# A change to a kernel

A Trainium2 kernel in raw Bass. Each change is traced through the code before it is run; then its result is given, and at the end why.

## The inputs

From the reference program:

~~~python
D_MODEL = 1024
BATCH = 1
SEQ = 256
DEPTH = 2
CTX_LEN = 256
GRID_W = 64
N_MOD = 9
D_FF = 2816
NORM_EPS = 1e-6
RWKV_HEAD = 64
D_RWKV = 3 * D_MODEL // 4
RWKV_HEADS = D_RWKV // RWKV_HEAD
DECAY_RANK = 64
ICLR_RANK = 64
GATE_RANK = 128
DECAY_SCALE = 0.606531
GN_EPS = 64e-5
D_FOURIER = D_MODEL // 4
FOURIER_GROUPS = 4
FOURIER_GROUP = D_FOURIER // FOURIER_GROUPS
D_A_IN = 3 * D_RWKV + DECAY_RANK + ICLR_RANK + GATE_RANK
D_EVEN_IN = D_A_IN + D_FOURIER
D_MIX_EVEN = D_RWKV + D_FOURIER
D_CONV = 3 * D_MODEL // 4
CONV_WIDTH = 31
POOL_WIDTHS = (2, 4, 8, 16)
D_POOL = D_MODEL // 4
POOL_GROUP = D_POOL // len(POOL_WIDTHS)
D_ODD_IN = 2 * D_CONV + D_POOL
D_MIX_ODD = D_CONV + D_POOL
HEAD_DIM = 64
ATTN_GROUPS = ((128, 1), (512, 4), (2048, 16))
N_GROUPS = len(ATTN_GROUPS)
HEADS_PER_GROUP = 6
N_ATTN_HEADS = N_GROUPS * HEADS_PER_GROUP
ATTN_WIDTH = N_ATTN_HEADS * HEAD_DIM
ATTN_OUT_WIDTH = HEADS_PER_GROUP * HEAD_DIM
NUM_BUCKETS = 32
MAX_DISTANCE = 2048
def setup_inputs(seed=0):
    out = dict(first_inputs(seed))
    for name, value in second_inputs(seed + 1).items():
        if name != "x":
            out[name + "_2"] = value
    return out
def setup_inputs(seed=0):
    import zlib
    import numpy as np
    out = dict(_drawn_inputs(seed))
    spreads = {}
    factors = {'ctx': 3.959,
     'c_ctx': 5.756,
     'e_k_k': 7.526,
     'e_gn_w': 7.342,
     'e_gn_b': 28.0,
     'o_conv_b': 8.0,
     'o_cnorm_g': 6.131,
     'o_pool_scale': 4.365,
     'rel_bias_2': 8.0,
     'b_in_2': 8.0}
    for name, (base, spread) in spreads.items():
        noise = np.random.default_rng([zlib.crc32(name.encode()), seed]).standard_normal(out[name].shape)
        drawn = base * np.exp(spread * noise) if base else spread * noise
        out[name] = __import__('jax').numpy.asarray(drawn.astype(out[name].dtype))
    for name, factor in factors.items():
        out[name] = (out[name] * factor).astype(out[name].dtype)
    return out
~~~

## The kernel

This version passes the check below. Parts that the changes do not touch are left out, as marked.

~~~python
from contextlib import ExitStack, contextmanager
import numpy as np
import concourse.bass as bass
from concourse import mybir
F32 = mybir.dt.float32
ALU = mybir.AluOpType
ACT = mybir.ActivationFunctionType
AX_X = mybir.AxisListType.X
P = 128
D = 1024
KD = D // P
SEQ = 256
# ... lines 13 to 21 left out
LAT = SEQ // P
# ... lines 23 to 37 left out
ADA_SHIFT = ADA_FIRST // 2
# ... lines 39 to 90 left out
    def step(self, name):
        engine = name.split(".")[0]
        assert name not in self.found, name
        self.count[engine] = self.count.get(engine, 0) + 1
        self.found[name] = [self.count[engine], 0]
        if engine in self.open:
            self.open[engine].append(name)
        return self.sems[engine], 1
    def past(self, name, i=0):
        if self.known is None:
            return self.sems[name.split(".")[0]], 1
        at, per = self.known[name]
        return self.sems[name.split(".")[0]], (at + per * i if per else at)
# ... lines 104 to 125 left out
        self.half = j % st.per_group
        self.item = g + (RING // st.per_group) * i
def program(nc, A, known):
    S = Steps(known)
    step, past = S.step, S.past
    with ExitStack() as ctx:
# ... lines 132 to 143 left out
        blk = sb("blk", P)
        ident = sb("ident", P)
# ... lines 146 to 151 left out
        ps = ctx.enter_context(nc.psum_tensor("ps", [P, 8, 512], F32))
        cursor = [0]
        def take(*shape):
            n = int(np.prod(shape))
            ap = arena[:, cursor[0]:cursor[0] + n]
            cursor[0] += n
            assert cursor[0] <= arena_floats, (cursor[0], shape)
            letters = "abcde"[:len(shape)]
            if len(shape) > 1:
                ap = ap.rearrange(f"p ({' '.join(letters)}) -> p {' '.join(letters)}",
                                  **dict(zip(letters[1:], shape[1:])))
            return ap
        def V(name, k=0, n=1):
            at = VEC[name][0]
            if isinstance(k, int):
                return vec[:, at + k:at + k + n]
            return vec[:, bass.ds(k + at, n)]
# ... lines 169 to 208 left out
        def slots_flat(name):
            st = ST[name]
            for j in range(st.slots):
# ... lines 212 to 216 left out
                s.opens, s.half = j % st.per_group == 0, j % st.per_group
                s.closes = s.half == st.per_group - 1
# ... lines 219 to 221 left out
        def pairs_of(s, name):
            return (4, 0) if name.endswith("_gu") else (min(4, 11 - 4 * s.half), 4 * s.half)
# ... lines 224 to 230 left out
        def squares_of(name):
            return (y[:, 0:2], 1) if name == "n1" else (squares.unsqueeze(1), 2)
# ... lines 233 to 271 left out
        four = take(LAT, 2, 2 * P)
# ... lines 273 to 280 left out
        am = take(2, 2, 4, 64)
        sig, rate = take(2, 512), take(2, 512)
        cum, cum2, p_inv = take(4, P), take(4, P), take(4, P)
# ... lines 284 to 289 stand in the diff
            .rearrange("p q (h c t) -> p q h c t", h=2, c=4)
        v_tok = h[:, 1, 0:4, :].rearrange("p (q x) t -> p q (x t)", q=2).rearrange("p q (c t) -> p q c t", c=4)
        y_tok = h[:, 1, 4:8, :].rearrange("p (q d) (c t) -> p q d c t", q=2, c=2)
        x_sb = z_f.rearrange("p a b -> p (a b)").rearrange("p (h c t) -> p h c t", h=2, c=4)
        spare = [z_a[:, n, SEQ:2 * SEQ] for n in (0, 1, 2, 3, 4, 5, 19)] + [take(SEQ) for _ in range(5)]
        y_ch, gn_cen, gn_sq, gn_std, kdsum, bonus = spare[0:6]
        bon_v, g_sb = spare[6:9], spare[9:12]
        kkr, kd = sg[:, 0], sg[:, 1]
# ... lines 298 to 361 left out
        y_a = h[:, 1, 0:6, :].rearrange("p a b -> p (a b)")[:, 0:3 * SEQ].rearrange("p (a b) -> p a b", a=3)
        rope = h[:, 1, 6:8, :]
# ... lines 364 to 369 stand in the diff
            return 5 if name == "n2" else 4
        def norm_sums(t):
            return 3 if t else 6
# ... lines 373 to 380 left out
        LEVELS = 6
        ORDER = ((2, 3, 0, 1), (3, 2, 1, 0))
        FIRST, SECOND = slice(0, 64), slice(64, P)
        def unit(u):
            return 0 <= u < UNITS
        def sides(u):
            return (FIRST, SECOND) if u % 2 == 0 else (SECOND, FIRST)
        def readout_of(p):
            t = KR - 1 if p == UNITS + 1 else (p - 4) // 2 if p % 2 == 0 else -1
            return t if 0 <= t < KR else None
# ... lines 391 to 401 left out
        def ada_turn(pair):
            return (pair if pair < ADA_SHIFT else pair - ADA_SHIFT) // ADA_RING
# ... lines 404 to 425 left out
        def _(pool):
            pool.dma_start(cond.rearrange("p a b -> p (a b)"), A["cond"].to_broadcast([P, 2 * D])).then_inc(cond_in, 16)
# ... lines 428 to 447 left out
            def level_of(u, lev):
                mask = level_mask[:, u % 2, lev].unsqueeze(1).to_broadcast([P, 8, 64])
# ... lines 450 to 497 left out
            for l in range(2):
                if l:
                    pool.wait_ge(psum_free, released("g_r0"))
                pool.dma_start(brow, A["brow"][l:l + 1, :].to_broadcast([P, 3328])).then_inc(brow_in, 16)
                pool.wait_ge(psum_free, released(f"out{l}"))
        @block.tensor
        def _(pe):
# ... lines 505 to 581 left out
            def seven(name, src, normed, behind):
                for s, stage in seven_slots(name):
# ... lines 584 to 588 left out
                    early, late = slice(0, P), slice(P, SEQ)
# ... lines 590 to 624 left out
            for j in range(KD):
                if j % 2 == 0:
                    pe.wait_ge(shift_landed[j // 2], 16)
                for half in range(2):
                    last = mm(ps[0:2, 6 + half, :], cond_k[:, j], ada_shifts[:, j // 2, j % 2, 512 * half:512 * half + 512],
# ... lines 630 to 632 left out
            for k in range(KD):
                last = mm(ps[:, 5, 2 * k:2 * k + 2], shift_rows[0:2, k * P:(k + 1) * P], ident[0:2, 0:2], start=True, stop=True)
# ... lines 635 to 664 left out
            linear("f1_0_down", lambda k: hid[:, k], 512, kts=11, tiles=1, behind=sums_behind("n1", 2),
                   half_ready=lambda half: f"dve.f1_0_hidden{half}")
            def key_norm(t):
# ... lines 668 to 674 stand in the diff
                if s.l == 9:
                    key_norm(0)
                for m in range(2):
                    both = 2 * E_IN_PAIRS[s.l] + m in BOTH_TILES
                    for k in range(KD):
                        if s.l == 0 and m == 0:
                            pe.wait_ge(*past(f"act.n1_y{k}"))
                        out = seg2(2 * s.par + m) if both else ps[:, 2 * s.par + m, 0:SEQ]
# ... lines 683 to 688 stand in the diff
                        last = mm(ps[:, 1 + c, ct * 256:(ct + 1) * 256], z_f[:, ct, c * P:(c + 1) * P], dft_c,
                                  start=True, stop=True)
                    last.then_inc(*step(f"pe.four_c{c}"))
            def fourier_tokens():
                pe.wait_ge(*past(f"act.four_c{LAT - 1}"))
# ... lines 694 to 698 left out
                                  start=(k == 0), stop=(k == 3))
                last.then_inc(*step("pe.four_t"))
# ... lines 701 to 707 stand in the diff
                q = u % 2
                if u == 0 and lev == 1:
# ... lines 710 to 712 left out
                for hd in range(2):
                    for c in range(4):
                        for rows in (FIRST, SECOND):
                            last = mm(ps[rows, 0, at(hd, c)], am[rows, lev % 2, hd, c], tri[rows, q, hd, c],
                                      start=True, stop=True)
                last.then_inc(*step(f"pe.x{u}_{lev}"))
            def level_t(u, lev):
# ... lines 720 to 724 left out
                for hd in range(2):
                    for c in range(4):
                        for rows in (sides(u)[:1] if lev == LEVELS - 1 else (FIRST, SECOND)):
                            last = mm(ps[rows, 0, at(hd, c)], tri_t[rows, q, hd, c], x_sb[rows, hd, c],
                                      start=True, stop=True)
                last.then_inc(*step(f"pe.t{u}_{lev}"))
                for hd in range(2):
                    for c in range(4):
                        for rows in (FIRST, SECOND):
                            last = mm(ps[rows, 1, at(hd, c)], x_sb[rows, hd, c], tri_t[rows, q, hd, c],
# ... lines 735 to 752 left out
            def part(lo, hi=None):
                return ps[:, 2, lo:lo + P if hi is None else hi]
            def chunk_rhs(u, j):
                t, d, g = u // 2, u % 2, u % 3
                c = ORDER[d][j]
                half = [slice(64 * hd, 64 * hd + 64) for hd in range(2)]
# ... lines 759 to 764 left out
                elif j - 1 < LAT:
# ... lines 766 to 768 left out
                for hd in range(2):
                    k0 = k_lat[:, g, hd, c, 0] if c < LAT else k_mix[:, g, hd, 0, c - LAT]
                    last = mm(ps[:, 2, half[hd]], k0, v_tok[:, t % 2, c, half[hd]], start=(hd == 0), stop=False,
                              skip_group_check=True)
                if j < 3:
                    last = mm(ps[:, 2, 256:384], k_tok[:, g, c], v_tok[:, t % 2, c], start=False, stop=False,
                              skip_group_check=True)
                    if j:
                        mm(ps[:, 2, 256:384], ident[:], state, start=False, stop=False, skip_group_check=True)
                if j >= LAT:
                    for hd in range(2):
                        mm(ps[:, 2, 384 + 64 * hd:448 + 64 * hd], k_lat[:, g, hd, c, 1], v_tok[:, t % 2, c, half[hd]],
# ... lines 781 to 785 left out
            def chunk_u(u, j):
# ... lines 787 to 793 left out
                for hd in range(2):
                    half = slice(64 * hd, 64 * hd + 64)
                    last = mm(ps[:, 2, P + 64 * hd:P + 64 * hd + 64], t_inv[:, d, hd, c], rhs[:, half],
                              start=False, stop=True, skip_group_check=True)
                last.then_inc(*step(f"pe.u{u}_{j}"))
            def chunk_y(u, j):
# ... lines 800 to 804 left out
                if j >= LAT:
                    for hd in range(2):
                        half = slice(64 * hd, 64 * hd + 64)
                        last = mm(ps[:, 2, 384 + 64 * hd:448 + 64 * hd], k_mix[:, g, hd, 1, c], nu_sb[:, half],
# ... lines 809 to 821 left out
            def values_tok(t):
                pe.wait_ge(*past(f"act.sig{t}"))
                for c in range(4):
                    last = nc.tensor.transpose(ps[:, 4, c * P:(c + 1) * P], z_a[:, 12 + t, c * P:(c + 1) * P], ident[:])
                last.then_inc(*step(f"pe.v_tok{t}"))
            def keys_tok(u):
# ... lines 828 to 830 left out
                for c in range(4):
                    last = nc.tensor.transpose(ps[:, 3, c * P:(c + 1) * P], bt[:, c * P:(c + 1) * P], ident[:])
# ... lines 833 to 836 left out
                for c in range(4):
                    last = nc.tensor.transpose(ps[:, 4, c * P:(c + 1) * P], kt_[:, c * P:(c + 1) * P], ident[:])
                last.then_inc(*step(f"pe.k_tok{u}"))
            def strict(u):
# ... lines 841 to 843 left out
                if u % 2:
                    t = readout_of(u - 1)
                    if t is not None:
                        pe.wait_ge(*past(f"dve.gn_cen{t}"))
                        pe.wait_ge(*past(f"act.gn_std{t}"))
                for c in range(4):
                    for i, own in enumerate((FIRST, SECOND)):
                        tok = slice(c * P + 64 * i, c * P + 64 * i + 64)
                        for hd, rows in enumerate((FIRST, SECOND)):
                            mm(ps[own, 5 + 2 * hd, 64 * c:64 * c + 64], bt[rows, tok], kr[rows, g, c, own],
                               start=True, stop=True)
                for c in range(4):
                    tok = slice(c * P + lo.start, c * P + lo.stop)
                    for hd, rows in enumerate((FIRST, SECOND)):
                        last = mm(ps[lo, 5 + 2 * hd, 256 + 64 * c:320 + 64 * c], bt[rows, tok], kr[rows, g, c, hi],
                                  start=True, stop=True)
                last.then_inc(*step(f"pe.strict{u}"))
            def key_products(u):
                g = u % 3
                if u % 2:
# ... lines 864 to 869 stand in the diff
                    tok = slice(c * P, (c + 1) * P)
                    for hd, rows in enumerate((FIRST, SECOND)):
                        last = mm(ps[:, (6, 3)[hd], 256 * c:256 * c + 256].rearrange("p (a t) -> p a t", a=2),
                                  kt_[rows, tok], kr[rows, g, c:c + 5:4, :], start=True, stop=True)
                last.then_inc(*step(f"pe.k_lat{u}"))
                for c in range(LAT):
                    for hd, rows in enumerate((FIRST, SECOND)):
                        mm(ps[:, 4 + hd, c * P:(c + 1) * P], kt_[rows, (LAT + c) * P:(LAT + c + 1) * P], kr[rows, g, LAT + c],
                           start=True, stop=True)
                for c in range(LAT):
                    for hd, rows in enumerate((FIRST, SECOND)):
                        last = mm(ps[:, 4 + hd, 256 + c * P:256 + (c + 1) * P], bt[rows, c * P:(c + 1) * P],
                                  kr[rows, g, 4 + c], start=True, stop=True)
                last.then_inc(*step(f"pe.k_mix{u}"))
            def first_level(u):
                pe.wait_ge(*past(f"pool.am{u}_0"))
                pe.wait_ge(*past(f"act.n_own{u}"))
                for hd in range(2):
                    for c in range(4):
                        for rows in (FIRST, SECOND):
                            last = mm(ps[rows, 7, at(hd, c)], am[rows, 0, hd, c], eye64[rows], start=True, stop=True)
                last.then_inc(*step(f"pe.x{u}_0"))
            def readout(t):
# ... lines 893 to 895 left out
                for c in range(LAT):
                    for d in range(2):
                        last = mm(ps[:, 6, c * P:(c + 1) * P], y_tok[:, t % 2, d, c], ident[:], start=(d == 0), stop=(d == 1))
                last.then_inc(*step(f"pe.y_ch{t}"))
            def readout_mean(t):
                pe.wait_ge(*past(f"act.y_ch{t}"))
# ... lines 902 to 908 stand in the diff
                mm(ps[:, 4, 0:SEQ], blk[:], bonus, start=True, stop=True).then_inc(*step(f"pe.coef{t}"))
            def between(p, n):
                chunk_step(p - 1, n - 1)
                u, t = p + 1, readout_of(p)
                if t is not None:
                    if n == 1:
                        readout(t)
                    elif n == 3:
# ... lines 917 to 922 stand in the diff
                        if u == 0:
                            fourier_columns()
                    elif n == 2 and u:
                        key_norm(u // 2)
                    elif n == 3:
# ... lines 928 to 933 stand in the diff
                        strict(u)
                    elif n == 11:
# ... lines 936 to 1031 left out
            for l in range(2):
                normed = "n6" if l == 0 else "ln01"
                def projected(s, name, numbers):
                    base, _ = stage_of(name)
                    sums = projection_sums(s, name)
                    early, late = slice(0, P), slice(P, SEQ)
# ... lines 1038 to 1059 left out
                def scores(n):
                    hd, qt = QT[n]
                    rows = slice((hd % 2) * 64, (hd % 2) * 64 + 64)
# ... lines 1063 to 1175 left out
                for s, name in joined_slots(l):
# ... lines 1177 to 1187 left out
                    for number in (1, 2, 5, 7, 6, 3, 4):
# ... lines 1189 to 1198 left out
                        if s.closes and number == 6:
                            last.then_inc(*step(f"pe.{s.key}_6"))
# ... lines 1201 to 1207 left out
        def _(act):
# ... lines 1209 to 1214 left out
            def norm(name, segs, l, idx, final=False):
                act.wait_ge(*past(f"pe.{name}_sum"))
                f(rs[:, 0:segs], seg2(norm_bank(name))[:, 0:segs], ACT.Sqrt, bias=V("eps6"), scale=1.0 / D) \
                    .then_inc(*step(f"act.{name}_std"))
                for k in range(KD):
# ... lines 1220 to 1226 left out
                    else:
                        for sgm in range(segs):
                            last = f(y[:, sgm, k], y[:, sgm, k], ACT.Identity,
                                     bias=mod[:, l, 3 * idx, k, sgm:sgm + 1])
                    last.then_inc(*step(f"act.{name}_y{k}"))
            def seven(name, normed=None):
                for s, stage in seven_slots(name):
                    if stage.endswith("_gu"):
                        act.wait_ge(slots_used, s.n + 1)
                    elif s.closes:
                        act.wait_ge(*past(f"pe.{s.key}_6"))
# ... lines 1238 to 1246 left out
            for n, mat in enumerate((ones, blk, ident)):
# ... lines 1248 to 1251 left out
            f(cond_k[:].rearrange("p a b -> p (a b)"), V("cond", 0, 2 * KD), ACT.Silu).then_inc(*step("act.cond_k"))
# ... lines 1253 to 1271 left out
            def fourier_copies():
                for c in range(LAT):
# ... lines 1274 to 1279 left out
            def key_square(t):
                act.wait_ge(*past(f"dve.kkr{t}"))
                f(kk, kkr, ACT.Square).then_inc(*step(f"act.kk_sq{t}"))
            def x_copy(u, lev):
                act.wait_ge(*past(f"pe.x{u}_{lev}"))
                rows = slice(0, P) if lev < LEVELS else sides(u)[1]
                f(flat(x_sb)[rows], ps[rows, 0, :], ACT.Copy).then_inc(*step(f"act.x{u}_{lev}"))
# ... lines 1287 to 1290 left out
            def decays(t):
                for n in (0, 2):
                    act.wait_ge(*past(f"pe.up{t}_{n}"))
                    dst, name = ((sig, "w0"), (rate, "a0"))[n // 2]
                    last = f(dst[:, 0], ps[:, 3 + n, :], ACT.Sigmoid, bias=V(name, t))
                last.then_inc(*step(f"act.sig_first{t}"))
            def decays_back(t):
                for n in (1, 3):
                    act.wait_ge(*past(f"pe.up{t}_{n}"))
                    dst, name = ((sig, "w0"), (rate, "a0"))[n // 2]
                    last = f(dst[:, 1], ps[:, 3 + n, :], ACT.Sigmoid, bias=V(name, t + 6))
                last.then_inc(*step(f"act.sig{t}"))
            def gate_values(t):
                act.wait_ge(*past(f"pe.up{t}"))
                f(g_sb[t % 3], ps[:, 7, 0:SEQ], ACT.Copy).then_inc(*step(f"act.g{t}"))
                act.wait_ge(*past(f"pe.v_tok{t}"))
# ... lines 1307 to 1313 stand in the diff
                if unit(u - 1):
                    act.wait_ge(*past(f"pe.k_mix{u - 1}"))
                own, ex, sign = (cum_f, cum2_f, -DS) if d == 0 else (cum2_f, cum_f, DS)
                f(mid[:, 1], mid[:, 0] if d == 0 else cum[:, :, P - 1], ACT.Exp, scale=-DS)
                f(p_inv_f, own, ACT.Exp, scale=-sign).then_inc(*step(f"act.exp_mid{u}"))
                act.wait_ge(*past(f"act.exp_mid{u}"))
                f(ex, ex, ACT.Exp, scale=sign)
                f(own, own, ACT.Exp, scale=sign).then_inc(*step(f"act.exp{u}"))
# ... lines 1322 to 1324 left out
                    last = f(dst[:, u % 3].rearrange("p c t -> p (c t)"), ps[:, bank, :], ACT.Copy)
                last.then_inc(*step(f"act.k_tok{u}"))
# ... lines 1327 to 1332 stand in the diff
                act.wait_ge(*past(f"dve.tt{u}_{LEVELS - 1}"))
                for rows in (FIRST, SECOND):
                    last = f(t_inv[rows, u % 2, :, :, rows].rearrange("p h c t -> p (h c) t"),
                             tri_t[rows, u % 2].rearrange("p h c t -> p (h c) t"), ACT.Copy)
                last.then_inc(*step(f"act.t_own{u}"))
            def fill(p, n):
                u, t = p + 1, readout_of(p)
                if t is not None:
# ... lines 1341 to 1343 left out
                    elif n == 3:
                        act.wait_ge(*past(f"dve.gn_cen{t}"))
# ... lines 1346 to 1352 stand in the diff
                        decays(u // 2)
                    elif n == 2:
# ... lines 1355 to 1412 left out
            for n in range(CONV_PE):
                k = CONV_DVE + n
                act.wait_ge(*past(f"pe.conv{n}"))
                f(u_acc[:, k], ps[:, CONV_BANKS[n], 0:SEQ], ACT.Identity, bias=V("conv_b", k)) \
                    .then_inc(*step(f"act.conv{k}"))
                f(u_sq[:, k], ps[:, CONV_BANKS[n], 0:SEQ], ACT.Square, bias=V("conv_b", k)).then_inc(*step(f"act.cn_sq{k}"))
# ... lines 1419 to 1421 left out
            f(rs[:, 0], ps[:, 4, 0:SEQ], ACT.Sqrt, bias=V("eps6"), scale=1.0 / RW).then_inc(*step("act.cn_std"))
# ... lines 1423 to 1433 left out
            act.dma_start(A["scratch"], dist_bias[0:18].unsqueeze(1).to_broadcast([18, P, 512])).then_inc(bias_out, 16)
            for l in range(2):
                def soften(n):
# ... lines 1437 to 1440 left out
                    f(view, view, ACT.Exp, bias=a_nm[:, n % 2:n % 2 + 1], accum_out=a_l[:, n % 2:n % 2 + 1]) \
# ... lines 1442 to 1447 left out
                def values_copy(n):
                    hd, qt = QT[n]
                    act.wait_ge(*past(f"pe.ya{l}_{n}"))
                    rows = slice((hd % 2) * 64, (hd % 2) * 64 + 64)
                    f(y_a[rows, hd // 2, qt * P:(qt + 1) * P], ps[rows, 7, n % 2 * P:(n % 2 + 1) * P], ACT.Copy) \
                        .then_inc(*step(f"act.ya{l}_{n}"))
                def first_product(s, name):
                    act.wait_ge(slots_used, s.n + 1)
                    f(projection_quads(s, name)[:, 3], quarters_bank(s)[:, 0], ACT.Identity, bias=V("b_in", bias_at(s, name))) \
# ... lines 1457 to 1474 left out
                for i in range(HALVES + 1):
# ... lines 1476 to 1478 left out
                    if i and i % 2 == 0:
# ... lines 1480 to 1483 left out
                        else:
                            pair = gates[:, 2 * at - 16:2 * at - 14]
                            f(pair, pair, ACT.Sigmoid).then_inc(*step(f"act.gate{l}_{at - 8}"))
# ... lines 1487 to 1495 left out
                    if h_v is not None:
                        act.wait_ge(*past(f"pe.ovar{l}_{h_v}"))
                        f(o_rs, ps[:, 7, SEQ:2 * SEQ], ACT.Sqrt, bias=V("eps5"), scale=1.0 / 512).then_inc(*step(f"act.ostd{l}_{h_v}"))
                def layer_norm(name, which):
# ... lines 1500 to 1503 left out
                    f(rs[:, 0], ps[:, 5, 0:SEQ], ACT.Sqrt, bias=V("eps5"), scale=1.0 / D).then_inc(*step(f"act.{name}_std"))
# ... lines 1505 to 1508 left out
                for s, name in joined_slots(l):
                    if s.closes:
                        act.wait_ge(*past(f"pe.{s.key}_6"))
# ... lines 1512 to 1517 left out
        def _(v):
            tt, ts, stt = nc.vector.tensor_tensor, nc.vector.tensor_scalar, nc.vector.scalar_tensor_tensor
# ... lines 1520 to 1525 left out
            def norm(name, segs, gains, behind_first=None, meanwhile=None):
# ... lines 1527 to 1529 left out
                nc.vector.reciprocal(rs[:, 0:segs], rs[:, 0:segs]).then_inc(*step(f"dve.{name}_rstd"))
# ... lines 1531 to 1581 left out
            def joined_tiles(s, used, closing, between=(), quad=None):
# ... lines 1583 to 1597 left out
                tt(quad[:, 0:2], quad[:, 5:6].to_broadcast([P, 2, P]), banks[:, 4:6], ALU.add).then_inc(*closing())
# ... lines 1599 to 1707 left out
            def gain_of(l, c):
                v.wait_ge(*past(f"dve.ada_sum{ada_sum_of(ADA_TILES * l + KD * (3 * c + 2) - 1 if l + c else KD - 1)}"))
                stt(gain[:, l, c].rearrange("p k s -> p (k s)"), mod[:, l, 3 * c + 1].rearrange("p k s -> p (k s)"), 1.0,
                    V("norm_g", 48 * l + 16 * c, 16), ALU.add, ALU.mult).then_inc(*step(f"dve.gain{l}_{c}"))
            def gate_of(l, c):
                v.wait_ge(*past(f"dve.ada_sum{ada_sum_of(ADA_TILES * l + KD * (3 * c + 3) - 1)}"))
                ts(gate[:, l, c].rearrange("p k s -> p (k s)"), mod[:, l, 3 * c + 2].rearrange("p k s -> p (k s)"),
# ... lines 1715 to 1718 left out
            def first_shifts():
                v.wait_ge(*past("pe.shifts_t"))
                tt(mod[:, 0, 0].rearrange("p k s -> p (k s)"), ps[:, 5, 0:2 * KD], V("ada_b", 0, 2 * KD), ALU.add) \
# ... lines 1722 to 1747 left out
            def wide_tiles(s):
# ... lines 1749 to 1751 left out
                tt(quad[:, 2:5:2], quad[:, 7:8].to_broadcast([P, 2, SEQ]), bank[:, 1:3], ALU.add) \
# ... lines 1753 to 1761 left out
                tt(quad[:, 0:2], quad[:, 5:6].to_broadcast([P, 2, SEQ]), bank[:, 4:6], ALU.add).then_inc(psum_free, 1)
# ... lines 1763 to 1803 left out
            ts(omu, V("mu", 0, 20), -1.0, 1.0, ALU.mult, ALU.add)
            ts(omka, V("k_a", 0, 6), -1.0, 1.0, ALU.mult, ALU.add)
            ts(hmu, V("mu", 0, 20), 0.5, None, ALU.mult).then_inc(*step("dve.mus"))
            v.wait_ge(*past("dve.mus"))
            v.wait_ge(*past("pool.pad_zero"))
            def scaled_key(t):
# ... lines 1810 to 1823 stand in the diff
                    nc.vector.tensor_copy(z_f, ps[:, 2 * s.par:2 * s.par + 2, 0:SEQ]).then_inc(psum_free, 1)
                    adaln(ADA_IN)
                    continue
                pad, t_ = shift_pad[:, s.par], shift_t[:, s.par]
                if all(n in BOTH_TILES for n in tiles):
                    segs, cuts = 2, [(slice(0, 2), 2)]
                elif not any(n in BOTH_TILES for n in tiles):
                    segs, cuts = 1, [(slice(0, 2), 1)]
                else:
                    segs, cuts = 2, [(slice(0, 1), 2), (slice(1, 2), 1)]
# ... lines 1834 to 1843 left out
                for m in range(2):
                    n = 2 if tiles[m] in BOTH_TILES else 1
                    ts(t_[:, m, 0:n], t_[:, m, 0:n], hmu[:, tiles[m]:tiles[m] + 1], None, ALU.mult) \
# ... lines 1847 to 1855 left out
                if s.l == 7:
# ... lines 1857 to 1859 left out
                    nc.vector.memset(mid[:], 0.0).then_inc(*step("dve.z_done"))
                    v.wait_ge(*past("dve.e_in_u5_z"))
# ... lines 1862 to 1870 stand in the diff
            eight = lambda ap: ap.rearrange("p h c t -> p (h c) t")
            eye_eight = eye64.unsqueeze(1).to_broadcast([P, 8, 64])
            def r_of(t):
                return z_a[:, t, 0:SEQ]
            def level_done(u, lev):
                q = u % 2
                v.wait_ge(*past(f"pe.t{u}_{lev}"))
                rows = sides(u)[0] if lev == LEVELS - 1 else slice(0, P)
                tt(eight(tri[rows, q]), eight(tri[rows, q]), four_eight(0)[rows], ALU.subtract) \
# ... lines 1880 to 1888 left out
            def joined(u):
                lo, hi = sides(u)
                v.wait_ge(*past(f"pe.tt{u}_{LEVELS}"))
                ts(t_inv[lo, u % 2, :, :, hi].rearrange("p h c t -> p (h c) t"),
                   ps[lo, 1, :].rearrange("p (n t) -> p n t", n=8), -1.0, None, ALU.mult).then_inc(*step(f"dve.t_off{u}"))
            def minus_u(u, j):
                if unit(u):
                    v.wait_ge(*past(f"pe.u{u}_{j}"))
                    ts(nu_sb, ps[:, 2, P:2 * P], -1.0, None, ALU.mult).then_inc(*step(f"dve.u{u}_{j}"))
            def chunk_out(u, j):
                if unit(u):
                    v.wait_ge(*past(f"pe.y{u}_{j}"))
                    if j < 3:
                        stt(state, ps[:, 2, 256:384], carry[:, u % 3, j:j + 1], blk[:], ALU.mult, ALU.mult) \
                            .then_inc(*step(f"dve.state{u}_{j}"))
                    if j >= LAT:
                        nc.vector.tensor_copy(y_tok[:, u // 2 % 2, u % 2, ORDER[u % 2][j]], ps[:, 2, 384:512]) \
                            .then_inc(*step(f"dve.y{u}_{j}"))
            def sums(u):
# ... lines 1908 to 1916 left out
                tt(cum, cum, mid[:, 0].unsqueeze(2).to_broadcast([P, 4, P]), ALU.subtract).then_inc(*step(f"dve.cen{u}"))
                v.wait_ge(*past(f"dve.cen{u}"))
                tt(cum2_f, cum_f, sig[:, d], ALU.subtract).then_inc(*step(f"dve.cum2_{u}"))
            def key_scales(u):
# ... lines 1921 to 1923 left out
                tt(bb, kk, rate[:, d], ALU.mult).then_inc(*step(f"dve.bb{u}"))
            def key_of(u):
                d, t = u % 2, u // 2
                v.wait_ge(*past(f"act.sig{t}"))
                ts(kd, rate[:, d], V("k_a", t), omka[:, t:t + 1], ALU.mult, ALU.add).then_inc(*step(f"dve.kd_a{u}"))
# ... lines 1929 to 1933 left out
                else:
                    tt(kdsum, kdsum, kd[:, 0:SEQ], ALU.add).then_inc(*step(f"dve.kdsum{u}"))
                    v.wait_ge(*past(f"dve.kdsum{u}"))
                    stt(bonus, r_of(t), V("r_k", t), kdsum, ALU.mult, ALU.mult).then_inc(*step(f"dve.bonus{t}"))
            def scaled(u):
# ... lines 1939 to 1945 left out
                tt(kr[:, g, 0:4], kk.rearrange("p (c t) -> p c t", c=4), ex, ALU.mult)
# ... lines 1947 to 1952 left out
            def masked_lat(u):
                d, g = u % 2, u % 3
                v.wait_ge(*past(f"pe.k_lat{u}"))
                for hd in range(2):
                    last = tt(k_lat[:, g, hd].rearrange("p c a t -> p c (a t)"),
                              ps[:, (6, 3)[hd], :].rearrange("p (c x) -> p c x", c=2),
                              pair_mask[:, d].rearrange("p a t -> p (a t)").unsqueeze(1).to_broadcast([P, 2, 2 * P]),
                              ALU.mult)
                last.then_inc(*step(f"dve.k_lat{u}"))
            def masked_mix(u):
                d, g = u % 2, u % 3
                v.wait_ge(*past(f"pe.k_mix{u}"))
                for hd in range(2):
                    last = tt(k_mix[:, g, hd], ps[:, 4 + hd, :].rearrange("p (a c t) -> p a c t", a=2, c=2),
                              pair_mask[:, d].unsqueeze(2).to_broadcast([P, 2, 2, P]), ALU.mult)
                last.then_inc(*step(f"dve.k_mix{u}"))
            def fill(p, n):
                u, t = p + 1, readout_of(p)
                if unit(u) and u % 2 == 0:
                    if n == 2 and u:
# ... lines 1973 to 1984 stand in the diff
                    elif n == 11:
                        masked_lat(u)
# ... lines 1987 to 2011 left out
                if t is not None:
                    if n == 3:
                        v.wait_ge(*past(f"pe.gn_sum{t}"))
                        v.wait_ge(*past(f"act.y_ch{t}"))
# ... lines 2016 to 2025 stand in the diff
                        tt(gn_cen, gn_cen, bon_v[t % 3], ALU.add).then_inc(*step(f"dve.gn_b{t}"))
                        v.wait_ge(*past(f"dve.gn_b{t}"))
                        tt(y[:, 0, t], gn_cen, g_sb[t % 3], ALU.mult).then_inc(*step(f"dve.mixed{t}"))
            for p in range(-1, UNITS + 2):
# ... lines 2030 to 2062 left out
                if p == UNITS:
                    first_weight_sums("f2_0", slice(0, 1))
# ... lines 2065 to 2074 left out
            def conv_tap(k, i):
                if i == 0:
                    v.wait_ge(psum_free, ST["o_in"].group + k + 3)
                    ts(u_acc[:, k], u_pad[:, k, 0:SEQ], V("conv_w", CONVW * k), V("conv_b", k), ALU.mult, ALU.add) \
                        .then_inc(*step(f"dve.conv{k}_0"))
                else:
                    v.wait_ge(*past(f"dve.conv{k}_{i - 1}"))
                    stt(u_acc[:, k], u_pad[:, k, i:i + SEQ], V("conv_w", CONVW * k + i), u_acc[:, k], ALU.mult, ALU.add) \
# ... lines 2083 to 2098 left out
            nc.vector.reciprocal(rs[:, 0], rs[:, 0]).then_inc(*step("dve.cn_rstd"))
            v.wait_ge(*past("dve.cn_rstd"))
            for k in range(KR):
                if k >= CONV_DVE:
                    v.wait_ge(*past(f"act.conv{k}"))
                last = stt(u_acc[:, k], u_acc[:, k], V("cnorm_g", k), rs[:, 0], ALU.mult, ALU.mult)
            last.then_inc(*step("dve.cn_y"))
            v.wait_ge(*past("pe.pool_w"))
            for m in range(2):
                last = ts(y[:, 0, 6 + m], ps[:, 7, m * SEQ:(m + 1) * SEQ], V("pool_scale", m), None, ALU.mult)
# ... lines 2109 to 2112 left out
            norm("n6", 1, lambda k, sgm: V("final_g", k), meanwhile=projection_slots(0)[0])
# ... lines 2114 to 2116 left out
            def projection_out(s, name, ahead):
# ... lines 2118 to 2150 left out
                tt(second, quad[:, 1:2].to_broadcast([P, 2, P]), bank[:, 4:6], ALU.add).then_inc(psum_free, 1)
# ... lines 2152 to 2166 left out
            for l in range(2):
# ... lines 2168 to 2170 left out
                for n in range(14):
                    if n == 9:
                        v.wait_ge(brow_in, 16 * (l + 1))
                        rows = brow[:, 0:1280].rearrange("p (n m t) -> p n m t", n=5, m=2)
                        tt(row_steps, rows[:, :, 1], rows[:, :, 0], ALU.subtract)
                        rows = brow[:, 1280:3328].rearrange("p (n m t) -> p n m t", n=8, m=2)
                        tt(ret_steps, rows[:, :, 1], rows[:, :, 0], ALU.subtract).then_inc(*step(f"dve.row_steps{l}"))
                        v.wait_ge(*past(f"dve.row_steps{l}"))
                    projection_out(*todo[n], todo[n + 2])
                def score(n):
# ... lines 2181 to 2184 left out
                    bias = strip.rearrange("p (g x) t -> p g x t", g=3)[:, :, hd, SEQ - width:]
# ... lines 2186 to 2188 left out
                    stt(view, src, 0.125, bias, ALU.mult, ALU.add).then_inc(*step(f"dve.s{l}_{n}"))
# ... lines 2190 to 2195 left out
                def weights_of(n):
# ... lines 2197 to 2199 left out
                    nc.vector.reciprocal(a_rl[:, n % 2:n % 2 + 1], a_l[:, n % 2:n % 2 + 1]).then_inc(*step(f"dve.rl{l}_{n}"))
                    v.wait_ge(*past(f"dve.rl{l}_{n}"))
                    ts(view, view, a_rl[:, n % 2:n % 2 + 1], None, ALU.mult).then_inc(*step(f"dve.p{l}_{n}"))
                def rotate(n):
                    pair = qk_r[:, 2 * n:2 * n + 2]
# ... lines 2205 to 2214 left out
                    tt(pair[:, 1], rot_b[:, 0], rot_a[:, 1], ALU.add).then_inc(*step(f"dve.rot{l}_{n}"))
# ... lines 2216 to 2250 left out
                for i in range(HALVES):
# ... lines 2252 to 2260 left out
                    if h_n is not None:
                        v.wait_ge(*past(f"act.ostd{l}_{h_n}"))
                        nc.vector.reciprocal(o_rs, o_rs).then_inc(*step(f"dve.ors{l}_{h_n}"))
                        v.wait_ge(*past(f"dve.ors{l}_{h_n}"))
                        tt(o_sb, o_sb, o_rs.unsqueeze(1).to_broadcast([P, 4, SEQ]), ALU.mult).then_inc(*step(f"dve.on{l}_{h_n}"))
# ... lines 2266 to 2288 left out
                for n, (s, name) in enumerate(joined):
# ... lines 2290 to 2301 left out
                    if rp:
# ... lines 2303 to 2307 left out
                        pair = y[:, 0, 2 * s.item:2 * s.item + 2]
                        tt(pair, pair, both, ALU.add).then_inc(*step(f"dve.mix{l}_{s.item}"))
# ... lines 2310 to 2320 left out
                def layer_norm(name, which):
# ... lines 2322 to 2328 left out
                    nc.vector.reciprocal(rs[:, 0], rs[:, 0]).then_inc(*step(f"dve.{name}_rstd"))
# ... lines 2330 to 2345 left out
def _constants():
    f = np.float32
    out = {}
    blk = np.kron(np.eye(2), np.ones((64, 64)))
# ... lines 2350 to 2357 left out
    pair = np.stack([np.stack([s < t, s <= t]), np.stack([s > t, s >= t])]).astype(float)
# ... lines 2359 to 2367 left out
    half = P
# ... lines 2369 to 2391 left out
def _layout(x):
# ... lines 2393 to 2405 left out
    rows = np.asarray(x["ada_w"], f)[0, :, 0:D].reshape(ADA_SHIFT, 2, P, D)
# ... lines 2407 to 2492 left out
    for _ in range(2):
# ... lines 2494 to 2498 left out
~~~

## The check

Each version is built for the chip and then run in the instruction-level simulator with its race detector on. The run must end, and the outputs must be finite and agree with the reference within bounds. A version can fail by a data race, a semaphore race, a deadlock, NaN or inf, wrong values, a read of memory that it has not written, or a refusal by the build. The simulator fills memory that was never written with NaN and refuses most reads of bytes that still belong to an earlier tile. The race detector takes semaphore waits and drains, with what follows from them, as order. Queue order serves between TensorE's matmuls and transposes, except in the row-tile case below; on another engine it does not order a compute instruction's write after an earlier compute instruction's read, whatever the distance. It also counts as data races, when nothing orders them, two engines on one PSUM bank and 32-partition quadrant, reads included; two matmuls from different row tiles of one tiling mode into one bank and quadrant; and two Pool instructions in which different Q7 cores both read or both write the same 16 partitions, the cores being counted from each operand's start partition. A wait on an engine's compute instruction covers its earlier compute instructions. Most reads of SBUF or PSUM bytes last written under another tensor's name are refused, padding included.

## Change 1, to the kernel above

~~~diff
--- before.py
+++ after.py
@@ -284,6 +284,7 @@
         kk = take(512)
         rhs, nu_sb, state = take(P), take(P), take(P)
         mid, carry = take(2, 4), take(3, 4)
+        key_rows, y_rows = take(4, 2), take(2, 2)
         tri = y[:, 1, 0:4, :].rearrange("p (q x) t -> p q (x t)", q=2) \
             .rearrange("p q (h c t) -> p q h c t", h=2, c=4)
         tri_t = y[:, 1, 4:8, :].rearrange("p (q x) t -> p q (x t)", q=2) \
@@ -364,6 +365,10 @@
         decay = y[:, 1].rearrange("p (h m) t -> p h m t", m=2)
         def tile_of(s, m, n=SEQ):
             return ps[:, s.par, m * SEQ:(m + 1) * SEQ] if n == SEQ else ps[:, 2 * s.par + m, 0:n]
+        def head_columns():
+            return blk[:, 0:P:64]
+        def over_head(rows, c, hd):
+            return rows[:, c, hd:hd + 1].to_broadcast([P, 64])
         def even_tile(m):
             return ps[:, (0, 1, 3, 4)[m // 2], m % 2 * SEQ:(m % 2 + 1) * SEQ]
         def norm_bank(name):
@@ -668,7 +673,16 @@
                 pe.wait_ge(*past(f"act.kk_sq{t}"))
                 if t:
                     pe.wait_ge(*past(f"act.sig{t}"))
-                mm(ps[:, norm_sums(t), :], blk[:], kk, start=True, stop=True).then_inc(*step(f"pe.kk_sum{t}"))
+                for c in range(4):
+                    last = mm(ps[:, norm_sums(t), 2 * c:2 * c + 2], kk[:, c * P:(c + 1) * P], head_columns(), start=True, stop=True)
+                last.then_inc(*step(f"pe.kk_sum{t}"))
+            def key_back(t):
+                pe.wait_ge(*past(f"dve.kk_rows{t}"))
+                for c in range(4):
+                    for hd, rows in enumerate((FIRST, SECOND)):
+                        last = mm(ps[rows, norm_sums(t), c * P:(c + 1) * P], over_head(key_rows, c, hd), ident[:],
+                                  start=True, stop=True)
+                last.then_inc(*step(f"pe.kk_back{t}"))
             for s in slots_flat("e_in"):
                 pe.wait_ge(landed[s.pos], landed_by("e_in", s))
                 pe.wait_ge(psum_free, s.group + 1)
@@ -683,6 +697,7 @@
                         last = mm(out, ring[:, s.pos, (k * 2 + m) * P:(k * 2 + m + 1) * P],
                                   y2(k) if both else y1(k), start=(k == 0), stop=(k == KD - 1))
                 last.then_inc(slots_used, 1)
+            key_back(0)
             def fourier_columns():
                 for c in range(LAT):
                     for ct in range(2):
@@ -701,7 +716,7 @@
             pe.wait_ge(psum_free, released("e_out"))
             pe.wait_ge(even_in, 32)
             pe.wait_ge(*past("act.mix_acts"))
-            pe.wait_ge(*past("dve.kk_max0"))
+            pe.wait_ge(*past("dve.kk0"))
             def at(hd, c):
                 return slice((4 * hd + c) * 64, (4 * hd + c) * 64 + 64)
             def level_x(u, lev):
@@ -864,6 +879,7 @@
                     t = readout_of(u - 1)
                     if t is not None:
                         pe.wait_ge(*past(f"act.y_ch{t}"))
+                        pe.wait_ge(*past(f"dve.gn_n{t}"))
                 pe.wait_ge(*past(f"act.k_tok{u}"))
                 pe.wait_ge(*past(f"act.n_off{u}"))
                 for c in range(LAT):
@@ -902,7 +918,15 @@
                 mm(ps[:, 7, 0:SEQ], blk[:], y_ch, start=True, stop=True).then_inc(*step(f"pe.gn_sum{t}"))
             def readout_var(t):
                 pe.wait_ge(*past(f"act.gn_sq{t}"))
-                mm(ps[:, 5, 0:SEQ], blk[:], gn_sq, start=True, stop=True).then_inc(*step(f"pe.gn_var{t}"))
+                for c in range(LAT):
+                    last = mm(ps[:, 5, 2 * c:2 * c + 2], gn_sq[:, c * P:(c + 1) * P], head_columns(), start=True, stop=True)
+                last.then_inc(*step(f"pe.gn_var{t}"))
+            def readout_back(t):
+                pe.wait_ge(*past(f"dve.gn_rows{t}"))
+                for c in range(LAT):
+                    for hd, rows in enumerate((FIRST, SECOND)):
+                        last = mm(ps[rows, 6, c * P:(c + 1) * P], over_head(y_rows, c, hd), ident[:], start=True, stop=True)
+                last.then_inc(*step(f"pe.gn_back{t}"))
             def bonus_sum(t):
                 pe.wait_ge(*past(f"dve.bonus{t}"))
                 pe.wait_ge(*past(f"dve.t{2 * t}_0"))
@@ -917,6 +941,8 @@
                         readout_mean(t)
                     elif n == 6:
                         readout_var(t)
+                    elif n == 8:
+                        readout_back(t)
                 if unit(u) and u % 2 == 0:
                     if n == 1:
                         features(u // 2)
@@ -928,6 +954,8 @@
                         values_tok(u // 2)
                         if u == 0:
                             fourier_tokens()
+                    elif n == 5 and u:
+                        key_back(u // 2)
                     elif n == 9:
                         keys_tok(u)
                     elif n == 10:
@@ -1307,7 +1335,8 @@
                 f(v_tok[:, t % 2].rearrange("p c t -> p (c t)"), ps[:, 4, :], ACT.Copy).then_inc(*step(f"act.v_tok{t}"))
             def key_std(t):
                 act.wait_ge(*past(f"dve.kk_max{t}"))
-                f(kk, kk, ACT.Sqrt).then_inc(*step(f"act.kk_std{t}"))
+                rows = key_rows.rearrange("p c h -> p (c h)")
+                f(rows, rows, ACT.Sqrt).then_inc(*step(f"act.kk_std{t}"))
             def exponents(u):
                 d = u % 2
                 act.wait_ge(*past(f"dve.cum2_{u}"))
@@ -1327,6 +1356,8 @@
             def strict_copies(u):
                 lo, hi = sides(u)
                 act.wait_ge(*past(f"pe.strict{u}"))
+                if u % 2 and readout_of(u - 1) is not None:
+                    act.wait_ge(*past(f"dve.gn_n{readout_of(u - 1)}"))
                 f(n_own[:, u % 2].rearrange("p h c t -> p h (c t)"), ps[:, 5:8:2, 0:256], ACT.Copy)                     .then_inc(*step(f"act.n_own{u}"))
                 f(n_off[lo, u % 2].rearrange("p h c t -> p h (c t)"), ps[lo, 5:8:2, 256:512], ACT.Copy)                     .then_inc(*step(f"act.n_off{u}"))
             def own_blocks(u):
@@ -1346,7 +1377,7 @@
                         f(gn_sq, gn_cen, ACT.Square).then_inc(*step(f"act.gn_sq{t}"))
                     elif n == 6:
                         act.wait_ge(*past(f"pe.gn_var{t}"))
-                        f(gn_std, ps[:, 5, 0:SEQ], ACT.Sqrt, bias=V("gneps"), scale=1.0 / 64) \
+                        f(y_rows.rearrange("p c h -> p (c h)"), ps[:, 5, 0:2 * LAT], ACT.Sqrt, bias=V("gneps"), scale=1.0 / 64) \
                             .then_inc(*step(f"act.gn_std{t}"))
                 if unit(u) and u % 2 == 0:
                     if n == 1:
@@ -1810,14 +1841,18 @@
                 ts(kkr, z_a[:, 6 + t, :], V("k_k", t), None, ALU.mult).then_inc(*step(f"dve.kkr{t}"))
             def key_clamp(t):
                 v.wait_ge(*past(f"pe.kk_sum{t}"))
-                ts(kk, ps[:, norm_sums(t), :], 1e-24, None, ALU.max).then_inc(*step(f"dve.kk_max{t}"))
-            def key_inverse(t, n):
+                ts(key_rows.rearrange("p c h -> p (c h)"), ps[:, norm_sums(t), 0:8], 1e-24, None, ALU.max) \
+                    .then_inc(*step(f"dve.kk_max{t}"))
+            def key_inverse(t):
                 v.wait_ge(*past(f"act.kk_std{t}"))
-                half = slice(SEQ * (n // 2 - 2), SEQ * (n // 2 - 1))
-                nc.vector.reciprocal(kk[:, half], kk[:, half]).then_inc(*step(f"dve.kk_inv{t}_{n}"))
-                v.wait_ge(*past(f"dve.kk_inv{t}_{n}"))
-                tt(kk[:, half], kk[:, half], kkr[:, half], ALU.mult).then_inc(*step(f"dve.kk{t}_{n}"))
+                rows = key_rows.rearrange("p c h -> p (c h)")
+                nc.vector.reciprocal(rows, rows).then_inc(*step(f"dve.kk_rows{t}"))
+            def key_unit(t):
+                v.wait_ge(*past(f"pe.kk_back{t}"))
+                tt(kk, ps[:, norm_sums(t), :], kkr, ALU.mult).then_inc(*step(f"dve.kk{t}"))
             for s in slots_flat("e_in"):
+                if s.l == 9:
+                    key_inverse(0)
                 v.wait_ge(slots_used, s.n + 1)
                 tiles = (2 * E_IN_PAIRS[s.l], 2 * E_IN_PAIRS[s.l] + 1)
                 if tiles[0] >= 20:
@@ -1862,9 +1897,8 @@
                     scaled_key(0)
                 elif s.l == 8:
                     key_clamp(0)
-                elif s.l == 9:
-                    key_inverse(0, 4)
-                    key_inverse(0, 6)
+                elif s.l == 10:
+                    key_unit(0)
             assert ada_at[0] == 2 * ADA_TILES
             v.wait_ge(*past("dve.e_in_u10_z"))
             four_eight = lambda bank: ps[:, bank, :].rearrange("p (n t) -> p n t", n=8)
@@ -1973,12 +2007,14 @@
                         key_clamp(u // 2)
                     elif n == 3:
                         sums(u)
-                    elif n in (4, 6) and u:
-                        key_inverse(u // 2, n)
+                    elif n == 4 and u:
+                        key_inverse(u // 2)
+                    elif n == 6 and u:
+                        key_unit(u // 2)
                     elif n == 5:
                         key_of(u)
                     elif n == 7:
-                        v.wait_ge(*past(f"dve.kk{u // 2}_6"))
+                        v.wait_ge(*past(f"dve.kk{u // 2}"))
                         key_scales(u)
                     elif n == 8:
                         scaled(u)
@@ -2016,10 +2052,12 @@
                         stt(gn_cen, ps[:, 7, 0:SEQ], -1.0 / 64, y_ch, ALU.mult, ALU.add).then_inc(*step(f"dve.gn_cen{t}"))
                     elif n == 7:
                         v.wait_ge(*past(f"act.gn_std{t}"))
-                        nc.vector.reciprocal(gn_std, gn_std).then_inc(*step(f"dve.gn_rstd{t}"))
-                        v.wait_ge(*past(f"dve.gn_rstd{t}"))
-                        tt(gn_cen, gn_cen, gn_std, ALU.mult).then_inc(*step(f"dve.gn_n{t}"))
+                        rows = y_rows.rearrange("p c h -> p (c h)")
+                        nc.vector.reciprocal(rows, rows).then_inc(*step(f"dve.gn_rows{t}"))
                     elif n == 8:
+                        v.wait_ge(*past(f"pe.gn_back{t}"))
+                        tt(gn_cen, gn_cen, ps[:, 6, 0:SEQ], ALU.mult).then_inc(*step(f"dve.gn_n{t}"))
+                    elif n == 9:
                         v.wait_ge(*past(f"dve.gn_n{t}"))
                         ts(gn_cen, gn_cen, V("gn_w", t), V("gn_b", t), ALU.mult, ALU.add).then_inc(*step(f"dve.gn_y{t}"))
                         v.wait_ge(*past(f"dve.gn_y{t}"))
~~~

### Trace

1. Hunks in order.
 - Arena: `key_rows` takes 8 floats per partition and `y_rows` takes 4.
 - Helpers: `head_columns` is `blk[:, 0:P:64]`. `over_head` broadcasts one column to [P, 64].
 - PE `key_norm`: four matmuls with N=2 into bank `norm_sums(t)` (6 for t=0, else 3). New `key_back` fills the same bank.
 - `key_back(0)` is issued after the `e_in` loop. The start wait becomes `dve.kk0`.
 - `key_products` gains a wait on `dve.gn_n{t}`.
 - `readout_var` becomes two N=2 matmuls in bank 5. `readout_back` writes bank 6 at n=8, and `key_back` runs at n=5.
 - ACT: square roots on the small rows, and a new wait in `strict_copies`.
 - DVE: clamp, inverse and unit steps rewritten, `gn_rows` at n=7, `gn_n` at n=8, the tail at n=9.

2. Arena space. Growth is 12 floats, 48 bytes per partition. `arena_floats` is on a line left out, so the assert cannot be totalled. Both tiles are live from `e_in` or the mixer on, as `kk` beside them is. No printed line shows a clash.

3. Arithmetic of `key_norm`. For c=0 the stationary operand is `kk[:, 0:128]`, 128 channels by 128 tokens, and the moving operand holds columns 0 and 64 of `blk`, which is `np.kron(np.eye(2), np.ones((64, 64)))`. The output [128 tokens, 2] holds one sum per head, at columns 0:2; c=3 gives 6:8. The clamp reads 0:8 and writes `key_rows` as (c h), the same order. All 8 floats are written before ACT reads them.

4. Arithmetic of `key_back`. Stationary [128, 64] repeats `key_rows[:, c, hd]`; moving is the identity. The output at row m, column n is `key_rows[n, c, hd]`, so rows 0-63 hold head 0 and rows 64-127 head 1, matching the channel layout of `kkr`. Output starts are partitions 0 and 64, legal column tiles. Each matmul uses all 128 contraction rows, so no row tiles differ. Does `start=True` on one write damage another? Per the Trainium skill's PSUM page, `first_mm` clears bits and not data, and nothing here accumulates later. Columns already written stay.

5. Zero-step stationary operand. An operand is a start address with step and count pairs, per the Trainium skill's SBUF page, and the partition dimension still steps one row. A step of 0 along the free dimension fits that form. The [P, 2] moving view steps 64 elements, also within the form.

6. Order of the key chain at t=0. DVE `kkr0` at l=7, ACT square, PE `kk_sum0` before slot 9, DVE clamp at the end of l=8, ACT root, DVE `key_inverse(0)` before slot 9's work, PE `key_back(0)` after slot 10, DVE `key_unit(0)` at the end of l=10. Could the early inverse deadlock? It needs `act.kk_std0`, which needs the clamp already issued. ACT's place for `key_std(0)` is left out; the printed dependencies hold no cycle.

7. Does the `continue` for tiles 20 and up skip `elif s.l == 10`? The code after the loop waits on `dve.e_in_u10_z`. The Fourier pair is pair 10 (tiles 20 and 21) and makes no such step before its `continue`, so the name must count l. Slot 10 is then a normal pair and reaches `key_unit(0)`.

8. Bank 6 at t=0. `e_in` tiles use banks 0 to 3. PE `key_back(0)` overwrites what the clamp read, and its wait on `dve.kk_rows0` covers the clamp. The next PE users of bank 6 follow the wait on `dve.kk0`, the last DVE read.

9. Middle trip, u=4, t=2, bank 3. PE sums at n=2, clamp at n=2, inverse at n=4, `key_back` at n=5, `key_unit` at n=6. `decays` reads bank 3, and `key_norm` waits `act.sig{t}`, which covers it. The next printed writer is `keys_tok` at n=9, which transposes `bt`, produced after `kk`; its wait lines are left out, but the data dependence on DVE's n=8 work covers n=6. `values_tok` at n=3 uses bank 4.

10. Rewrites of `kk` and `key_rows`. `key_unit` writes `kk` after `pe.kk_back`, and PE's `kk_sum` read came earlier on that queue. The clamp of t+1 writes `key_rows` after `pe.kk_sum{t+1}`, behind `key_back(t)`. `key_scales` waits `dve.kk{t}` at n=7, replacing the removed `_6` name.

11. Readouts. p=4 gives t=0 with u=5, so all but the last (t=5) fall on odd u, apart from key norms on even u. `y_ch` fills bank 6 at n=1 and ACT copies it; `readout_mean` waits `act.y_ch`, so `gn_back` at n=8 is behind that read. ACT writes four variance roots into `y_rows`, DVE inverts them at n=7, PE reads them at n=8, DVE multiplies bank 6 into `gn_cen`. The next ACT write of `y_rows` waits `pe.gn_var{t+1}`, behind `gn_back`.

12. Who touches bank 6 after that multiply? `key_products(u)` with odd u waits `dve.gn_n{t}`. `strict_copies` reads `ps[:, 5:8:2]`, banks 5 and 7 without bank 6, and it too waits `gn_n`. `strict` writes banks 5 and 7, whose readers `gn_cen` and `act.gn_std` it awaits. Nothing conflicts.

13. Last trips. t=4 at p=12 and t=5 at p=13 have no `key_products` between them. Does `readout(5)` overwrite bank 6 under DVE's `gn_n4`? Its waits are left out. It must consume `y_tok` of unit 11, whose last chunk is stepped through `chunk_step(p - 1, n - 1)` during p=12; the last output appears to follow n=8, and a wait on it would cover `gn_n4`. After t=5, `even_tile` names banks 0, 1, 3 and 4, not 6.

14. DVE tail. n=9 waits `gn_n`, then runs the chain to `mixed{t}`. n runs at least to 11 for units; the bound at p=13 is not printed, and nothing shows a shorter one.

15. Weighing. Every printed new access has a producer, a wait and legal shapes. The riskiest access is DVE's late read of bank 6 in `gn_n`, closed by `pe.wait_ge(*past(f"dve.gn_n{t}"))` for odd units and, for the last pair, by the data dependence of step 13. Residual risk lies in that last pair, ACT's placement of `key_std(0)` and the arena size. The forecast is a pass.

Verdict before the run: it passes the check (chance of passing: 72 in 100).

### Result

The version passed the check.

## Why change 1 passed

A near version was refused by the build:

~~~text
AssertionError: matmul: the stationary operand (lhsT) lowers to [[36500, 128], [1, 2], [0, 64]], which must be a [K, M] pattern with exactly one free dimension (got 3 dims including the partition dim); slice or rearrange lhsT so its free dims merge (the compiler back end: "RHS AP can only have one free dimension")
  line 2378, in _trace: return {name: tuple(at) for name, at in program(nc, A, known).found.items()}
  line 508, in program: @block.tensor
  line 698, in _: key_back(0)
  line 682, in key_back: last = mm(ps[:, norm_sums(t), c * P:(c + 1) * P], over_head(key_rows[:, c]), ident[:], start=True, stop=True)
~~~

From that version to this one:

~~~diff
--- before.py
+++ after.py
@@ -368,6 +368,6 @@
         def head_columns():
             return blk[:, 0:P:64]
-        def over_head(pair):
-            return pair.unsqueeze(2).to_broadcast([P, 2, 64])
+        def over_head(rows, c, hd):
+            return rows[:, c, hd:hd + 1].to_broadcast([P, 64])
         def even_tile(m):
             return ps[:, (0, 1, 3, 4)[m // 2], m % 2 * SEQ:(m % 2 + 1) * SEQ]
@@ -680,5 +680,7 @@
                 pe.wait_ge(*past(f"dve.kk_rows{t}"))
                 for c in range(4):
-                    last = mm(ps[:, norm_sums(t), c * P:(c + 1) * P], over_head(key_rows[:, c]), ident[:], start=True, stop=True)
+                    for hd, rows in enumerate((FIRST, SECOND)):
+                        last = mm(ps[rows, norm_sums(t), c * P:(c + 1) * P], over_head(key_rows, c, hd), ident[:],
+                                  start=True, stop=True)
                 last.then_inc(*step(f"pe.kk_back{t}"))
             for s in slots_flat("e_in"):
@@ -923,5 +925,6 @@
                 pe.wait_ge(*past(f"dve.gn_rows{t}"))
                 for c in range(LAT):
-                    last = mm(ps[:, 6, c * P:(c + 1) * P], over_head(y_rows[:, c]), ident[:], start=True, stop=True)
+                    for hd, rows in enumerate((FIRST, SECOND)):
+                        last = mm(ps[rows, 6, c * P:(c + 1) * P], over_head(y_rows, c, hd), ident[:], start=True, stop=True)
                 last.then_inc(*step(f"pe.gn_back{t}"))
             def bonus_sum(t):
@@ -1354,4 +1357,6 @@
                 lo, hi = sides(u)
                 act.wait_ge(*past(f"pe.strict{u}"))
+                if u % 2 and readout_of(u - 1) is not None:
+                    act.wait_ge(*past(f"dve.gn_n{readout_of(u - 1)}"))
                 f(n_own[:, u % 2].rearrange("p h c t -> p h (c t)"), ps[:, 5:8:2, 0:256], ACT.Copy)                     .then_inc(*step(f"act.n_own{u}"))
                 f(n_off[lo, u % 2].rearrange("p h c t -> p h (c t)"), ps[lo, 5:8:2, 256:512], ACT.Copy)                     .then_inc(*step(f"act.n_off{u}"))
~~~

The most fragile new access is the stationary operand that spreads one value per head over 64 output rows. The near version built it for both heads at once: `pair.unsqueeze(2).to_broadcast([P, 2, 64])`. The message prints that as `[[36500, 128], [1, 2], [0, 64]]`: 128 partitions, then a step of 1 over the two heads and a step of 0 over 64 copies. Those two free dimensions cannot merge into one step, and the message states the rule: lhsT must be "a [K, M] pattern with exactly one free dimension". The build stopped at `key_back(0)`.

This version takes one head, `rows[:, c, hd:hd + 1].to_broadcast([P, 64])`, whose single free dimension is a step of 0 over 64. Two matmuls write `ps[rows, ...]` for `FIRST` and `SECOND`, so the output partitions carry the head split that the operand no longer does. `readout_back` had the same form and got the same split; it was not reached by the near version's run.

The rule comes from the message. The Trainium skill's SBUF page allows an operand several step and count pairs in general, which is wider than this rule for lhsT.

The wait on `gn_n` added in `strict_copies` is a separate difference. Its absence was not run, because the build ended first.

On a chip. No chip run of this version is shown, and a pass in the simulator leaves that open.

The trace in hindsight. The forecast was right. Step 4 comes nearest to the deciding point: 64 columns per head, outputs at partitions 0 and 64. Step 5 accepted the operand because step and count pairs allow a step of 0, but that argument would equally have accepted the refused operand with two free dimensions; the limit of one was never tested.



Step 2 left the arena total open, and steps 6, 7, 9 and 13 rested partly on left-out lines: where `key_std(0)` stands, how the slots are named, the waits of `keys_tok` and of `readout`. The pass settles that the arena holds 12 more floats and, in the simulator, that bank 6 is ordered in the last two readouts.

To carry over. When a matmul's stationary operand becomes a broadcast view, write out its step and count pairs and check that everything after the partition dimension merges into one; two heads each repeated 64 times do not.
